# A change to a kernel

A Trainium2 kernel in Tile for eight cores. Each change is traced through the code before it is run; then its result is given, and at the end why.

## The inputs

From the reference program:

~~~python
D_MODEL = 1024
BATCH = 1
SEQ = 2048
DEPTH = 1
GRID_W = 64
CTX_LEN = 256
MLA_HEADS = 8
MLA_Q_RANK = 256
MLA_KV_RANK = 256
MLA_NOPE = 64
MLA_ROPE = 32
MLA_V = 64
MLA_SCALE = (MLA_NOPE + MLA_ROPE) ** -0.5
Q_BLOCK = 128
RET_HEADS = 4
RET_DK = 128
RET_DV = 128
RET_CHUNK = 128
D_FF = 2816
CONV_WIDTH = 3
ROPE_BASE = 10000.0
EPS = 1e-6
MLA_WIDTH = MLA_HEADS * MLA_V
RET_WIDTH = RET_HEADS * RET_DV
MIX_WIDTH = MLA_WIDTH + RET_WIDTH
IN_SIZES = (MLA_Q_RANK, MLA_KV_RANK, MLA_ROPE, RET_HEADS * RET_DK, RET_HEADS * RET_DK, RET_WIDTH, RET_WIDTH)
IN_SPLITS = tuple(int(v) for v in np.cumsum(IN_SIZES)[:-1])
IN_COLS = int(sum(IN_SIZES))
kernel_name = 'hybrid_mla_retention_dit_block'
_drawn_inputs = setup_float32
def setup_float32(seed: int = 0) -> dict:
    key = jax.random.key(0)
    ks = jax.random.split(key, 21)
    nrm = lambda k, shape, scale: jax.random.normal(k, shape, jnp.float32) * scale
    h = jnp.arange(RET_HEADS, dtype=jnp.float32)
    decay_init = jnp.log(-jnp.log(1.0 - 2.0 ** (-5.0 - h)))
    return {
        'x': nrm(ks[0], (BATCH, SEQ, D_MODEL), 1.0),
        'c': nrm(ks[1], (BATCH, D_MODEL), 1.0),
        'ctx': nrm(ks[2], (BATCH, CTX_LEN, D_MODEL), 1.0),
        'c_ctx': nrm(ks[3], (D_MODEL,), 1.0),
        'w_ada': nrm(ks[4], (DEPTH, D_MODEL, 6 * D_MODEL), 0.5 * D_MODEL ** -0.5),
        'b_ada': nrm(ks[5], (DEPTH, 6 * D_MODEL), 0.02),
        'g_norm1': 1.0 + nrm(ks[6], (DEPTH, D_MODEL), 0.02),
        'w_in': nrm(ks[7], (DEPTH, D_MODEL, IN_COLS), D_MODEL ** -0.5),
        'g_q': 1.0 + nrm(ks[8], (DEPTH, MLA_Q_RANK), 0.02),
        'w_uq': nrm(ks[9], (DEPTH, MLA_Q_RANK, MLA_HEADS * (MLA_NOPE + MLA_ROPE)), MLA_Q_RANK ** -0.5),
        'g_kv': 1.0 + nrm(ks[10], (DEPTH, MLA_KV_RANK), 0.02),
        'w_ukv': nrm(ks[11], (DEPTH, MLA_KV_RANK, MLA_HEADS * (MLA_NOPE + MLA_V)), MLA_KV_RANK ** -0.5),
        'ret_decay': decay_init[None, None, :] + nrm(ks[12], (DEPTH, 2, RET_HEADS), 0.05),
        'g_ret': 1.0 + nrm(ks[13], (DEPTH, RET_WIDTH), 0.02),
        'w_out': nrm(ks[14], (DEPTH, MIX_WIDTH, D_MODEL), MIX_WIDTH ** -0.5),
        'g_norm2': 1.0 + nrm(ks[15], (DEPTH, D_MODEL), 0.02),
        'w_up': nrm(ks[16], (DEPTH, D_MODEL, 2 * D_FF), D_MODEL ** -0.5),
        'conv_w': nrm(ks[17], (DEPTH, CONV_WIDTH, 2 * D_FF), CONV_WIDTH ** -0.5),
        'conv_b': nrm(ks[18], (DEPTH, 2 * D_FF), 0.02),
        'w_down': nrm(ks[19], (DEPTH, D_FF, D_MODEL), D_FF ** -0.5),
        'g_final': 1.0 + nrm(ks[20], (D_MODEL,), 0.02),
    }
def setup_float32(seed=0):
    import zlib
    import numpy as np
    out = dict(_drawn_inputs(seed))
    spreads = {}
    factors = {'ctx': 3.08,
     'c_ctx': 2.945,
     'g_norm1': 8.0,
     'g_q': 8.0,
     'w_uq': 3.984,
     'g_kv': 8.0,
     'g_ret': 8.0,
     'g_norm2': 8.0,
     'conv_b': 8.0,
     'g_final': 2.947}
    for name, (base, spread) in spreads.items():
        noise = np.random.default_rng([zlib.crc32(name.encode()), seed]).standard_normal(out[name].shape)
        drawn = base * np.exp(spread * noise) if base else spread * noise
        out[name] = __import__('jax').numpy.asarray(drawn.astype(out[name].dtype))
    for name, factor in factors.items():
        out[name] = (out[name] * factor).astype(out[name].dtype)
    return out
def setup_inputs():
    return {k: jnp.asarray(v).astype(jnp.bfloat16) for k, v in setup_float32(0).items()}
~~~

## The kernel

This version passes the check below. Parts that the changes do not touch are left out, as marked.

~~~python
import numpy as np
import ml_dtypes
import concourse.bass as bass
# ... lines 4 to 9 stand in the diff
ALU = mybir.AluOpType
AX = mybir.AxisListType
GROUPS = [list(range(8))]
EPS = 1e-6
MLA_SCALE = 96.0 ** -0.5
RET_SCALE = 128.0 ** -0.5
def input_shard_spec():
    ax = ("core_a", "core_b", "hbm")
    return {
# ... lines 19 to 50 left out
def kernel(tc, ins, outs):
    nc = tc.nc
    V, S, G, T, SY = nc.vector, nc.scalar, nc.gpsimd, nc.tensor, nc.sync
    pid = nc.partition_id()
# ... lines 55 to 61 left out
    with st:
        P = st.enter_context(tc.sbuf_pool(name="P", bufs=1))
        X = st.enter_context(tc.sbuf_pool(name="X", bufs=1))
        PS = st.enter_context(tc.psum_pool(name="PS", bufs=2))
# ... lines 66 to 71 left out
        def big(shape, dt=F32):
            return PS.tile(shape, dt, name="big", tag="big", bufs=2)
        def one(shape, dt=F32):
            return PS.tile(shape, dt, name="one", tag="one", bufs=2)
        w_in = xt([128, 8, 2592], BF, "w_in")
        w_ada1 = xt([128, 8, 256], BF, "w_ada1")
        w_ada2 = xt([128, 8, 512], BF, "w_ada2")
        hT = xt([128, 8, 256], BF, "hT")
        hcT = xt([128, 8, 256], BF, "hcT")
        xc = xt([128, 2, 1024], BF, "xc")
        w_uq = xt([128, 2, 768], BF, "w_uq")
        w_ukv = xt([128, 2, 8, 128], BF, "w_ukv")
        w_uo = xt([128, 2, 128], BF, "w_uo")
        w_cx = xt([128, 8, 192], BF, "w_cx")
        qk_s = xt([96, 8, 512], BF, "qk_s")
# ... lines 87 to 90 left out
        dtab = xt([128, 4, 384], BF, "dtab")
        xi = xt([128, 2, 4, 256], BF, "xi")
        rqk = xt([128, 2, 2, 512], BF, "rqk")
        rv = xt([128, 2, 512], BF, "rv")
        sg = xt([128, 2, 512], BF, "sg")
        kz = xt([128, 2, 2, 512], BF, "kz")
        Ssend = xt([128, 8, 2, 64], BF, "Ssend")
        Srecv = xt([128, 8, 2, 64], BF, "Srecv")
        Tst = xt([128, 8, 2, 64], F32, "Tst")
        Tsend = xt([128, 8, 2, 64], BF, "Tsend")
        Trecv = xt([128, 8, 2, 64], BF, "Trecv")
        assert xoff[0] <= 90112 + 39936, xoff
        late = {}
        def xo(shape, dt, name, offset):
            late[name] = X.tile(shape, dt, name=name, offset=offset)
            return late[name]
        ADA = 41472
        ident = P.tile([128, 128], BF, name="ident")
# ... lines 109 to 111 left out
        smB = P.tile([128, 128], BF, name="smB")
        smC = P.tile([128, 128], BF, name="smC")
        sT0 = P.tile([128, 16], F32, name="sT0")
        sTA = P.tile([128, 68], F32, name="sTA")
        sTB = P.tile([128, 88], F32, name="sTB")
        sTC = P.tile([128, 88], F32, name="sTC")
        gt1b = P.tile([128, 1024], BF, name="gt1b")
        gt2b = P.tile([128, 1024], BF, name="gt2b")
        gfb = P.tile([128, 1024], BF, name="gfb")
        modo1 = P.tile([128, 4], F32, name="modo1")
        moda1 = P.tile([128, 8, 4], F32, name="moda1")
        modo2 = P.tile([128, 4], F32, name="modo2")
        moda2 = P.tile([128, 8, 4], F32, name="moda2")
        mod2 = P.tile([128, 32], F32, name="mod2")
        SH = P.tile([128, 2, 8], F32, name="SH")
        AB = P.tile([128, 3, 8], F32, name="AB")
        gtb = P.tile([128, 16], BF, name="gtb")
        sil = P.tile([128, 16], F32, name="sil")
        silf = P.tile([128, 16], F32, name="silf")
        siluc = P.tile([128, 8, 2, 2], BF, name="siluc")
        neghalf = P.tile([128, 8], F32, name="neghalf")
        ones = P.tile([128, 1], BF, name="ones")
        lg = P.tile([128, 8], F32, name="lg")
        rdb = P.tile([128, 8], BF, name="rdb")
        grb = P.tile([128, 512], BF, name="grb")
# ... lines 137 to 139 left out
        QK = A2.tile([97, 8, 512], BF, name="QK")
        KTc = A2.tile([97, 256], BF, name="KTc")
        vs = A2.tile([128, 8, 2, 64], BF, name="vs")
        os_ = [A2.tile([128, 8, 64], BF, name="os%d" % t) for t in range(2)]
        or_ = [A2.tile([128, 8, 64], BF, name="or%d" % t) for t in range(2)]
        vr = A2.tile([128, 8, 2, 64], BF, name="vr")
        Vp = A2.tile([128, 18, 65], BF, name="Vp")
        oret = A2.tile([128, 2, 512], BF, name="oret")
        oT = A2.tile([128, 8, 256], BF, name="oT")
        def wt(shape, dt, tag, bufs=2):
            return A2.tile(shape, dt, name=tag, tag=tag, bufs=bufs)
# ... lines 151 to 153 left out
        S.activation(out=silf[:, 0:1], in_=neghalf[:, 0:1], func=ACT.Silu)
        S.dma_start(out=sm0[0:8, :], in_=ins["c"][0].rearrange("(a b) -> a b", b=128))
        S.dma_start(out=sm0[8:16, :], in_=ins["c_ctx"][:].rearrange("(a b) -> a b", b=128))
        wad = ins["w_ada"][0].rearrange("(k p) c -> p k c", p=128)
        SY.dma_start(out=x_sb[:], in_=ins["x"][0].rearrange("(t p) d -> p t d", p=128))
        SY.dma_start(out=w_ada1[:], in_=wad[:, :, bass.ds(256 * pid, 256)])
        win = ins["w_in"][0].rearrange("(k p) c -> p k c", p=128)
        SY.dma_start(out=w_in[:, :, 256:544], in_=win[:, :, 256:544])
        SY.dma_start(out=w_in[:, :, 0:256], in_=win[:, :, 0:256])
# ... lines 163 to 165 left out
        G.dma_start(out=smB[0:88, :], in_=cw[0:88])
        G.dma_start(out=smC[0:44, :], in_=cw[88:132])
        G.dma_start(out=smC[44:88, :], in_=ins["conv_b"][0].rearrange("(a b) -> a b", b=128))
        tp = one([128, 16], BF)
        T.transpose(tp[:], sm0[:], ident[0:16, 0:16])
        V.tensor_copy(out=sT0[:], in_=tp[:])
        S.activation(out=sil[:], in_=sT0[:], func=ACT.Silu)
        sv = sil[:].rearrange("p (v k) -> p k v", v=2)
        V.tensor_copy(out=siluc[:, :, 0, :], in_=sv)
        V.tensor_tensor(out=siluc[:, :, 1, :], in0=sv, in1=siluc[:, :, 0, :], op=ALU.subtract)
        pm = one([128, 2, 4])
        for j in range(2):
# ... lines 178 to 184 stand in the diff
        V.tensor_scalar(out=sTA[:, 8:16], in0=sTA[:, 8:16], scalar1=1.0, scalar2=None, op0=ALU.add)
        V.tensor_scalar(out=sTA[:, 32:40], in0=sTA[:, 32:40], scalar1=1.0, scalar2=None, op0=ALU.add)
        def rsqrt_cols(src, n, scale, tag, psum=False):
            r = wt([128, n], F32, tag + "r")
            t = wt([128, n], F32, tag + "m")
            V.tensor_scalar(out=t[:], in0=src, scalar1=scale, scalar2=EPS, op0=ALU.mult, op1=ALU.add)
            G.tensor_tensor(out=r[:], in0=t[:], in1=neghalf[:, 0:n], op=ALU.pow)
            return r
        def diag_T(src, tag):
            ss = wt([128, 2], F32, tag + "ss")
            for t in range(2):
                junk = wt([128, 1024], BF, "junk", 1)
                S.activation(out=junk[:], in_=src[:, t, :], func=ACT.Square, accum_out=ss[:, t:t + 1])
            r = rsqrt_cols(ss[:], 2, 1.0 / 1024, tag)
            rh = wt([128, 2], BF, tag + "h")
            rl = wt([128, 2], F32, tag + "l")
            V.tensor_copy(out=rh[:], in_=r[:])
            V.tensor_tensor(out=rl[:], in0=r[:], in1=rh[:], op=ALU.subtract)
            dg = wt([128, 2, 2, 128], BF, "dg", 1)
            for t in range(2):
                V.tensor_scalar(out=dg[:, t, 0, :], in0=ident[:], scalar1=r[:, t:t + 1], scalar2=None, op0=ALU.mult)
                V.tensor_scalar(out=dg[:, t, 1, :], in0=ident[:], scalar1=rl[:, t:t + 1], scalar2=None, op0=ALU.mult)
            halves = []
            for hf in range(2):
                ps = big([128, 4, 256])
                for k in range(4):
                    for t in range(2):
                        for e in range(2):
                            T.matmul(ps[:, k, t * 128:(t + 1) * 128], lhsT=src[:, t, (hf * 4 + k) * 128:(hf * 4 + k + 1) * 128], rhs=dg[:, t, e, :], start=(e == 0 and t == 0 and k % 2 == 0), stop=e == 1, skip_group_check=True)
                halves.append(ps)
            return halves
        def affine_T(halves, dst, a, b):
            for k in range(8):
                o = dst(k)
                i = halves[k // 4][:, k % 4, :]
                if k % 2 == 0:
                    S.activation(out=o, in_=i, func=ACT.Identity, scale=a(k), bias=b(k))
                else:
                    V.tensor_scalar(out=o, in0=i, scalar1=a(k), scalar2=b(k), op0=ALU.mult, op1=ALU.add)
# ... lines 224 to 230 left out
        V.tensor_copy(out=w_ukv[0:1, 0, 0, 0:1], in_=moda1[0:1, 0, 0:1])
        first = SY.dma_start(out=w_ukv[:], in_=ins["w_ukv"][0].rearrange("(k p) (h c) -> p k h c", p=128, c=128))
        with tc.issue_after(first.ins):
            SY.dma_start(out=ropem[:], in_=ropem_d[bass.ds(pid, 1)].rearrange("o p t f -> p (o t) f"))
            SY.dma_start(out=w_uq[:], in_=ins["w_uq"][0].rearrange("(k p) c -> p k c", p=128))
            SY.dma_start(out=w_in[:, :, 1056:1312], in_=win[:, :, 1056:1312])
            SY.dma_start(out=w_in[:, :, 1312:1568], in_=win[:, :, 1312:1568])
            SY.dma_start(out=rope[:], in_=rope_d[bass.ds(pid, 1)].rearrange("o p t f -> p (o t) f"))
            SY.dma_start(out=cst[:], in_=const_d[:])
            SY.dma_start(out=rdb[:], in_=ins["ret_decay"][0].rearrange("a b -> (a b)").partition_broadcast(128))
            for a in (1568, 1824):
                SY.dma_start(out=w_in[:, :, a:a + 256], in_=win[:, :, a:a + 256])
# ... lines 243 to 257 stand in the diff
            a = wt([128, n, f], dt, tag + "a", bufs)
            b = wt([128, n, f], dt, tag + "b", bufs)
            cb_ = cos.unsqueeze(1).to_broadcast([128, n, f])
            bv = b[:].rearrange("p n (g two w) -> p n g two w", g=g, two=2)
            xv = xin.rearrange("p n (g two w) -> p n g two w", g=g, two=2)
            sv_ = sin.rearrange("p (g two w) -> p g two w", g=g, two=2)
            def mul(o, i0, i1):
                if r is None:
                    V.tensor_tensor(out=o, in0=i0, in1=i1, op=ALU.mult)
# ... lines 267 to 283 left out
        def latents(i):
# ... lines 285 to 290 left out
            pss = PS.tile([128, 2], F32, name="pss", tag="m", bufs=1)
# ... lines 292 to 309 left out
        for t in range(2):
# ... lines 311 to 313 left out
                    T.matmul(pkv[:, 4 * n:4 * n + 4, :], lhsT=cT[:, 2 + k, t * 128:(t + 1) * 128], rhs=w_ukv[:, k, 4 * n:4 * n + 4, :], start=k == 0, stop=k == 1)
            S.activation(out=k_sb[:, t, :, 0:64], in_=pkv[:, :, 0:64], func=ACT.Identity, scale=rk_[:, t:t + 1])
            V.tensor_scalar(out=vs[:, :, t, :], in0=pkv[:, :, 64:128], scalar1=rk_[:, t:t + 1], scalar2=None, op0=ALU.mult)
            to_heads(k_sb, t, 256)
        for t in range(2):
            pq = big([128, 8, 128])
            for n in range(2):
                for k in range(2):
                    T.matmul(pq[:, 4 * n:4 * n + 4, 0:96], lhsT=cT[:, k, t * 128:(t + 1) * 128], rhs=w_uq[:, k, n * 384:(n + 1) * 384], start=k == 0, stop=k == 1)
# ... lines 323 to 330 stand in the diff
        V.tensor_scalar(out=lg[:], in0=lg[:], scalar1=-1.0, scalar2=None, op0=ALU.mult)
        zeta = wt([128, 2, 2, 4], F32, "zeta", 1)
        for dr in range(2):
            for t in range(2):
                c0 = 1280 + dr * 2 + t
                V.tensor_tensor(out=zeta[:, dr, t, :], in0=lg[:, dr * 4:dr * 4 + 4], in1=cst[:, c0:c0 + 1].to_broadcast([128, 4]), op=ALU.mult)
        S.activation(out=zeta[:], in_=zeta[:], func=ACT.Exp)
        zown = wt([128, 2, 2], F32, "zown", 1)
        gown = wt([128, 2], F32, "gown", 1)
        hown = pid // 2
        V.tensor_copy(out=zown[:].unsqueeze(3), in_=zeta[:, :, :, bass.ds(hown, 1)])
        V.tensor_copy(out=gown[:].unsqueeze(2), in_=lg[:].rearrange("p (d h) -> p d h", d=2)[:, :, bass.ds(hown, 1)])
        S.activation(out=gown[:], in_=gown[:], func=ACT.Exp, scale=256.0)
# ... lines 344 to 350 left out
        def proj(t, c0):
            pp = one([128, 512])
            for k in range(8):
                T.matmul(pp[:], lhsT=hT[:, k, t * 128:(t + 1) * 128], rhs=w_in[:, k, c0:c0 + 512], start=k == 0, stop=k == 7)
            return pp
        def rproj(qk, c0, cs):
            for t in range(2):
                pp = proj(t, c0)
                raw = wt([128, 512], BF, "raw")
                S.copy(out=raw[:], in_=pp[:])
                rope_apply(rqk[:, qk, t, :].rearrange("p (h d) -> p h d", h=4), raw[:].rearrange("p (h d) -> p h d", h=4),
                           rope[:, t, cs:cs + 128], rope[:, t, cs + 128:cs + 256], 4, 1, 64, "rr")
        rproj(1, 1056, 256)
        for t in range(2):
            pp = proj(t, 1568)
            S.copy(out=rv[:, t, :], in_=pp[:])
        for dr in range(2):
            for t in range(2):
                V.tensor_tensor(out=kz[:, dr, t, :].rearrange("p (h d) -> p h d", h=4), in0=rqk[:, 1, t, :].rearrange("p (h d) -> p h d", h=4),
                                in1=zeta[:, dr, t, :].unsqueeze(2).to_broadcast([128, 4, 128]), op=ALU.mult)
            pst = one([128, 512])
            for h in range(4):
# ... lines 373 to 516 stand in the diff
                lq = QK[0:96, 4 * (j % 2) + t, (j // 2) * 128:(j // 2) * 128 + 128]
                for c in range(2):
                    pb = big([128, 2, 512])
                    for n in range(2):
                        s0 = c * 4 + n * 2
                        T.matmul(pb[:, n, :], lhsT=lq, rhs=QK[0:96, s0:s0 + 2, 256:512], start=True, stop=True)
                    V.tensor_reduce(out=mx[:, t, c:c + 1], in_=pb[:], axis=AX.XY, op=ALU.max)
                pb = one([128, 512])
                T.matmul(pb[:, 0:256], lhsT=lq, rhs=KTc[0:96, :], start=True, stop=True)
                V.tensor_reduce(out=mx[:, t, 2:3], in_=pb[:, 0:256], axis=AX.X, op=ALU.max)
            nm = wt([128, 4], BF, "nm")
            V.tensor_reduce(out=nm[:], in_=mx[:], axis=AX.X, op=ALU.max, negate=True)
            pm = PS.tile([128, 512], F32, name="pmm", tag="m", bufs=1)
            for t in range(4):
                T.matmul(pm[:, t * 128:(t + 1) * 128], lhsT=nm[:, t:t + 1].to_broadcast([128, 128]), rhs=ident[:], start=True, stop=True)
            V.tensor_copy(out=QK[96:97, 4 * (j % 2):4 * (j % 2) + 4, (j // 2) * 128:(j // 2) * 128 + 128], in_=pm[96:97, :].rearrange("p (a b) -> p a b", a=4))
        def attend(j):
            po = PS.tile([128, 4, 65], F32, name="po", tag="o", bufs=1)
            rq = QK[0:97, 4 * (j % 2):4 * (j % 2) + 4, (j // 2) * 128:(j // 2) * 128 + 128]
            for kt in range(18):
                ps = one([128, 512])
                lk = QK[0:97, kt // 2, 256 + (kt % 2) * 128:384 + (kt % 2) * 128] if kt < 16 else KTc[0:97, (kt - 16) * 128:(kt - 15) * 128]
                T.matmul(ps[:], lhsT=lk, rhs=rq, start=True, stop=True)
# ... lines 540 to 556 stand in the diff
                T.transpose(pot[:, p, :], or_[t][:, 2 * p:2 * p + 2, :].rearrange("p a c -> p (a c)"), ident[:])
            V.tensor_copy(out=oT[:, 0:4, t * 128:(t + 1) * 128], in_=pot[:])
            pp = big([128, 2, 512])
            for n in range(2):
                T.matmul(pp[:, n, :], lhsT=ident[:], rhs=x_sb[:, t, n * 512:(n + 1) * 512], start=True, stop=False)
            for i, k in enumerate((4, 5, 6, 7, 0, 1, 2, 3)):
                for n in range(2):
                    T.matmul(pp[:, n, :], lhsT=oT[:, k, t * 128:(t + 1) * 128], rhs=w_o[:, k, n * 512:(n + 1) * 512], start=False, stop=i == 7)
            pf = pp[:].rearrange("p a b -> p (a b)")
# ... lines 566 to 579 stand in the diff
                    S.activation(out=o, in_=ps[:, k, :], func=ACT.Identity, scale=AB[:, 2, k:k + 1], bias=mod2[:, 8 + k:9 + k])
# ... lines 581 to 595 stand in the diff
        def w1(j):
            return sTB[:, 44 + j:45 + j]
        def w2(j):
# ... lines 599 to 605 stand in the diff
        A2s.close()
        B = st.enter_context(tc.sbuf_pool(name="B", bufs=2, reuse_waits="tile"))
        act = xo([128, 22, 256], BF, "act", 90112 + 28704)
        w_dn = B.tile([128, 22, 1024], BF, name="w_dn", bufs=1)
        wdn = ins["w_down"][0].rearrange("(k p) c -> p k c", p=128)
        V.tensor_copy(out=w_dn[0:1, 0, 0:1], in_=hal[0:1, 1, 0:1])
        first = SY.dma_start(out=w_dn[:, 0:2, :], in_=wdn[:, 0:2, :])
        with tc.issue_after(first.ins):
# ... lines 614 to 632 left out
        for j in range(22):
# ... lines 634 to 636 left out
            S.activation(out=sgm[:], in_=g[:], func=ACT.Silu)
            G.tensor_tensor(out=act[:, j, :], in0=a[:], in1=sgm[:], op=ALU.mult)
        gath = xo([128, 2, 8, 1024], BF, "gath", 0)
        oview = outs[0][0].rearrange("(r t p) d -> p t r d", t=2, p=128)
        for t in range(2):
            pd = big([128, 2, 512])
            for k in range(22):
                for n in range(2):
# ... lines 645 to 659 stand in the diff
~~~

## The check

Each version is built for the chip and then run in the instruction-level simulator with its race detector on. The run must end, and the outputs must be finite and agree with the reference within bounds. A version can fail by a data race, a semaphore race, a deadlock, NaN or inf, wrong values, a read of memory that it has not written, or a refusal by the build. The simulator fills memory that was never written with NaN and refuses most reads of bytes that still belong to an earlier tile. Tile gives a tile its slot at its first write; tiles of one tag take their slots in the order in which the code first writes them, while other ready work may be reordered; a deadlock over slots is found when the kernel is built.

## Change 1, to the kernel above

~~~diff
--- before.py
+++ after.py
@@ -4,6 +4,7 @@
 from concourse import mybir
 from concourse.masks import make_identity
 from concourse.kernels.custom_comms import mesh
+from concourse.libnrt import PhysicalAddress, get_dma_mask_from_physical, logical_to_physical_core_id
 BF = mybir.dt.bfloat16
 F32 = mybir.dt.float32
 ACT = mybir.ActivationFunctionType
@@ -178,7 +179,7 @@
             for k in range(8):
                 T.matmul(pm[:, j, :], lhsT=w_ada1[:, k, j * 128:(j + 1) * 128], rhs=siluc[:, k].rearrange("p h v -> p (h v)"), start=k == 0 and j == 0, stop=k == 7, skip_group_check=True)
         V.tensor_reduce(out=modo1[:].rearrange("p (j v) -> p j v", v=2), in_=pm[:].rearrange("p j (h v) -> p j v h", h=2), axis=AX.X, op=ALU.add)
-        mesh.tile_mesh_allgather_device(tc, moda1[:], modo1[:], "R p f -> S p R f", replica_groups=GROUPS)
+        mesh.tile_mesh_allgather_device(tc, moda1[:], modo1[:], "R p f -> S p R f", replica_groups=GROUPS, stream="x1")
         tp = one([128, 68], BF)
         T.transpose(tp[:], smA[0:68, :], ident[0:68, 0:68])
         V.tensor_copy(out=sTA[:], in_=tp[:])
@@ -243,15 +244,6 @@
             SY.dma_start(out=xc[:], in_=ins["ctx"][0].rearrange("(t p) d -> p t d", p=128))
             for a in (544, 800):
                 SY.dma_start(out=w_in[:, :, a:a + 256], in_=win[:, :, a:a + 256])
-            SY.dma_start(out=w_cx[:, :, 0:128], in_=win[:, :, bass.ds(1056 + 128 * (pid // 2), 128)])
-            SY.dma_start(out=w_cx[:, :, 128:192], in_=win[:, :, bass.ds(1568 + 64 * pid, 64)])
-            SY.dma_start(out=w_uo[:], in_=ins["w_ukv"][0].rearrange("(k p) c -> p k c", p=128)[:, :, bass.ds(128 * pid, 128)])
-            for a in (2080, 2336):
-                SY.dma_start(out=w_in[:, :, a:a + 256], in_=win[:, :, a:a + 256])
-            SY.dma_start(out=grb[:], in_=ins["g_ret"][0].partition_broadcast(128))
-            SY.dma_start(out=w_ada2[:, 0:4], in_=wad[:, 0:4, bass.ds(2048 + 512 * pid, 512)])
-            SY.dma_start(out=w_ada2[:, 4:8], in_=wad[:, 4:8, bass.ds(2048 + 512 * pid, 512)])
-            SY.dma_start(out=gfb[:], in_=ins["g_final"][:].partition_broadcast(128))
         def rope_apply(out, xin, cos, sin, n, g, w, tag, dt=BF, r=None):
             f = g * 2 * w
             bufs = 2 if n * f < 512 else 1
@@ -323,8 +315,16 @@
             S.activation(out=q_sb[:, t, :, 0:64], in_=pq[:, :, 0:64], func=ACT.Identity, scale=rq_[:, t:t + 1])
             rope_apply(q_sb[:, t, :, 64:96], pq[:, :, 64:96], ropem[:, t, 0:32], ropem[:, t, 32:64], 8, 2, 8, "qr", F32, rq_[:, t:t + 1])
             to_heads(q_sb, t, 0)
-        mesh.tile_mesh_alltoall_device(tc, QK[0:96], qk_s[:], replica_groups=GROUPS)
-        mesh.tile_mesh_alltoall_device(tc, vr[:].rearrange("p s t c -> p s (t c)"), vs[:].rearrange("p s t c -> p s (t c)"), replica_groups=GROUPS)
+        mesh.tile_mesh_alltoall_device(tc, QK[0:96], qk_s[:], replica_groups=GROUPS, stream="x2")
+        mesh.tile_mesh_alltoall_device(tc, vr[:].rearrange("p s t c -> p s (t c)"), vs[:].rearrange("p s t c -> p s (t c)"), replica_groups=GROUPS, stream="x3")
+        V.tensor_copy(out=w_in[0:1, 0, 2080:2081], in_=QK[0:1, 0, 0:1])
+        first = SY.dma_start(out=w_in[:, :, 2080:2336], in_=win[:, :, 2080:2336])
+        with tc.issue_after(first.ins):
+            SY.dma_start(out=w_in[:, :, 2336:2592], in_=win[:, :, 2336:2592])
+            SY.dma_start(out=grb[:], in_=ins["g_ret"][0].partition_broadcast(128))
+            SY.dma_start(out=w_ada2[:, 0:4], in_=wad[:, 0:4, bass.ds(2048 + 512 * pid, 512)])
+            SY.dma_start(out=w_ada2[:, 4:8], in_=wad[:, 4:8, bass.ds(2048 + 512 * pid, 512)])
+            SY.dma_start(out=gfb[:], in_=ins["g_final"][:].partition_broadcast(128))
         V.memset(QK[96:97, :, 256:512], 1.0)
         V.memset(KTc[96:97, :], 1.0)
         S.activation(out=lg[:], in_=rdb[:], func=ACT.Exp)
@@ -373,144 +373,7 @@
                 for t in range(2):
                     T.matmul(pst[:, h * 128:(h + 1) * 128], lhsT=kz[:, dr, t, h * 128:(h + 1) * 128], rhs=rv[:, t, h * 128:(h + 1) * 128], start=t == 0 and h == 0, stop=t == 1, skip_group_check=True)
             S.copy(out=Ssend[:, :, dr, :], in_=pst[:].rearrange("p (s c) -> p s c", c=64))
-        mesh.tile_mesh_alltoall_device(tc, Srecv[:].rearrange("p s d c -> p s (d c)"), Ssend[:].rearrange("p s d c -> p s (d c)"), replica_groups=GROUPS)
-        xch = diag_T(xc, "nx")
-        affine_T(xch, lambda k: hcT[:, k, :], lambda k: AB[:, 1, k:k + 1], lambda k: SH[:, 1, k:k + 1])
-        cTc = wt([128, 2, 256], BF, "cTc", 1)
-        sqc = wt([128, 2, 256], BF, "sqc", 1)
-        kc_sb = wt([128, 2, 96], BF, "kc_sb", 1)
-        vc = wt([128, 2, 64], BF, "vc", 1)
-        kcz = wt([128, 2, 2, 128], BF, "kcz", 1)
-        pcc = one([128, 2, 256])
-        for j in range(2):
-            for k in range(8):
-                T.matmul(pcc[:, j, :], lhsT=w_in[:, k, 256 + j * 128:384 + j * 128], rhs=hcT[:, k, :], start=k == 0 and j == 0, stop=k == 7, skip_group_check=True)
-            S.activation(out=sqc[:, j, :], in_=pcc[:, j, :], func=ACT.Square)
-            V.tensor_scalar(out=cTc[:, j, :], in0=pcc[:, j, :], scalar1=sTA[:, 66 + j:67 + j], scalar2=None, op0=ALU.mult)
-        pss = PS.tile([128, 2], F32, name="pss", tag="m", bufs=1)
-        for t in range(2):
-            for j in range(2):
-                T.matmul(pss[:, t:t + 1], lhsT=sqc[:, j, t * 128:(t + 1) * 128], rhs=ones[:], start=j == 0 and t == 0, stop=j == 1, skip_group_check=True)
-        rc_ = rsqrt_cols(pss[:], 2, 1.0 / 256, "cc", True)
-        pb = one([128, 2, 256])
-        for t in range(2):
-            for k in range(8):
-                T.matmul(pb[:, t, 0:32], lhsT=hcT[:, k, t * 128:(t + 1) * 128], rhs=w_in[:, k, 512:544], start=k == 0 and t == 0, stop=k == 7, skip_group_check=True)
-            for k in range(8):
-                T.matmul(pb[:, t, 32:224], lhsT=hcT[:, k, t * 128:(t + 1) * 128], rhs=w_cx[:, k, :], start=False, stop=k == 7, skip_group_check=True)
-        V.tensor_copy(out=kc_sb[:, :, 64:96], in_=pb[:, :, 0:32])
-        S.copy(out=vc[:], in_=pb[:, :, 160:224])
-        for dr in range(2):
-            for t in range(2):
-                V.tensor_scalar(out=kcz[:, dr, t, :], in0=pb[:, t, 32:160], scalar1=zown[:, dr, t:t + 1], scalar2=None, op0=ALU.mult)
-        pv = one([128, 2, 128])
-        for t in range(2):
-            for k in range(2):
-                T.matmul(pv[:, t, :], lhsT=cTc[:, k, t * 128:(t + 1) * 128], rhs=w_uo[:, k, :], start=k == 0 and t == 0, stop=k == 1, skip_group_check=True)
-            S.activation(out=kc_sb[:, t, 0:64], in_=pv[:, t, 0:64], func=ACT.Identity, scale=rc_[:, t:t + 1])
-            V.tensor_scalar(out=Vp[:, 16 + t, 0:64], in0=pv[:, t, 64:128], scalar1=rc_[:, t:t + 1], scalar2=None, op0=ALU.mult)
-        pkt = one([128, 2, 128], BF)
-        for t in range(2):
-            T.transpose(pkt[0:96, t, :], kc_sb[:, t, :], ident[:])
-        V.tensor_copy(out=KTc[0:96, :].rearrange("p (t c) -> p t c", t=2), in_=pkt[0:96])
-        V.memset(Vp[:, :, 64:65], 1.0)
-        V.tensor_copy(out=Vp[:, 0:16, 0:64], in_=vr[:].rearrange("p r t c -> p (r t) c"))
-        pst = PS.tile([128, 2, 64], F32, name="pst", tag="m", bufs=1)
-        for dr in range(2):
-            for t in range(2):
-                T.matmul(pst[:, dr, :], lhsT=kcz[:, dr, t, :], rhs=vc[:, t, :], start=t == 0 and dr == 0, stop=t == 1, skip_group_check=True)
-        V.tensor_copy(out=Tst[:, 0, 0, :], in_=pst[:, 0, :])
-        V.tensor_copy(out=Tst[:, 7, 1, :], in_=pst[:, 1, :])
-        for c in range(7):
-            V.scalar_tensor_tensor(out=Tst[:, c + 1, 0, :], in0=Tst[:, c, 0, :], scalar=gown[:, 0:1], in1=Srecv[:, c, 0, :], op0=ALU.mult, op1=ALU.add)
-            V.scalar_tensor_tensor(out=Tst[:, 6 - c, 1, :], in0=Tst[:, 7 - c, 1, :], scalar=gown[:, 1:2], in1=Srecv[:, 7 - c, 1, :], op0=ALU.mult, op1=ALU.add)
-        S.copy(out=Tsend[:], in_=Tst[:])
-        mesh.tile_mesh_alltoall_device(tc, Trecv[:].rearrange("p s d c -> p s (d c)"), Tsend[:].rearrange("p s d c -> p s (d c)"), replica_groups=GROUPS)
-        pm = PS.tile([128, 4, 2], F32, name="pm2", tag="m", bufs=1)
-        for j in range(4):
-            for k in range(8):
-                T.matmul(pm[:, j, :], lhsT=w_ada2[:, k, j * 128:(j + 1) * 128], rhs=siluc[:, k, :, 0], start=k == 0 and j == 0, stop=k == 7, skip_group_check=True)
-        V.tensor_reduce(out=modo2[:], in_=pm[:], axis=AX.X, op=ALU.add)
-        mesh.tile_mesh_allgather_device(tc, moda2[:], modo2[:], "R p f -> S p R f", replica_groups=GROUPS)
-        V.tensor_tensor(out=mod2[:], in0=moda2[:].rearrange("p r j -> p (r j)"), in1=sTA[:, 16:48], op=ALU.add)
-        V.tensor_tensor(out=AB[:, 2, :], in0=mod2[:, 16:24], in1=sTA[:, 56:64], op=ALU.mult)
-        V.tensor_copy(out=gtb[:, 0:8], in_=mod2[:, 0:8])
-        V.tensor_copy(out=gtb[:, 8:16], in_=mod2[:, 24:32])
-        rproj(0, 544, 0)
-        for t in range(2):
-            pp = proj(t, 2080)
-            sgt = wt([128, 512], BF, "raw")
-            S.activation(out=sgt[:], in_=pp[:], func=ACT.Silu)
-            V.tensor_tensor(out=sg[:, t, :], in0=sgt[:], in1=grb[:], op=ALU.mult)
-        qkT = xo([128, 8, 256], BF, "qkT", ADA)
-        qx = xo([128, 2, 4, 256], BF, "qx", ADA + 4096)
-        attd = xo([128, 4, 2, 256], BF, "attd", ADA + 8192)
-        for t in range(2):
-            ptr = one([128, 8, 128], BF)
-            for qk in range(2):
-                for h in range(4):
-                    T.transpose(ptr[:, qk * 4 + h, :], rqk[:, qk, t, h * 128:(h + 1) * 128], ident[:])
-            S.copy(out=qkT[:, :, t * 128:(t + 1) * 128], in_=ptr[:])
-        for dr in range(2):
-            V.tensor_tensor(out=qx[:, dr], in0=qkT[:, 0:4, :], in1=xi[:, dr], op=ALU.mult)
-        for h in range(4):
-            pat = one([128, 2, 256])
-            for k in range(2):
-                T.matmul(pat[:, k, :], lhsT=qkT[:, 4 + h, k * 128:(k + 1) * 128], rhs=qkT[:, h, :], start=True, stop=True)
-            for k in range(2):
-                V.tensor_tensor(out=attd[:, h, k, :], in0=pat[:, k, :], in1=dtab[:, h, (1 - k) * 128:(3 - k) * 128], op=ALU.mult)
-        for t in range(2):
-            py = one([128, 4, 128])
-            for h in range(4):
-                for k in range(2):
-                    T.matmul(py[:, h, :], lhsT=attd[:, h, k, t * 128:(t + 1) * 128], rhs=rv[:, k, h * 128:(h + 1) * 128], start=k == 0 and h == 0, stop=False, skip_group_check=True)
-                for dr in range(2):
-                    T.matmul(py[:, h, :], lhsT=qx[:, dr, h, t * 128:(t + 1) * 128], rhs=Trecv[:, 2 * h:2 * h + 2, dr, :], start=False, stop=dr == 1, skip_group_check=True)
-            bst = wt([128, 4, 6], F32, "bst")
-            mv = wt([128, 4, 2], F32, "mv")
-            for h in range(4):
-                V.bn_stats(out=bst[:, h, :], in_=py[:, h, :])
-                V.bn_aggr(out=mv[:, h, :], in_=bst[:, h, :])
-            r = rsqrt_cols(mv[:, :, 1], 4, 1.0, "gn")
-            nb = wt([128, 4], F32, "nb")
-            V.scalar_tensor_tensor(out=nb[:], in0=mv[:, :, 0], scalar=-1.0, in1=r[:], op0=ALU.mult, op1=ALU.mult)
-            yn = wt([128, 4, 128], BF, "yn")
-            for h in range(4):
-                S.activation(out=yn[:, h, :], in_=py[:, h, :], func=ACT.Identity, scale=r[:, h:h + 1], bias=nb[:, h:h + 1])
-            V.tensor_tensor(out=oret[:, t, :], in0=yn[:].rearrange("p h d -> p (h d)"), in1=sg[:, t, :], op=ALU.mult)
-            pot = one([128, 4, 128], BF)
-            for h in range(4):
-                T.transpose(pot[:, h, :], oret[:, t, h * 128:(h + 1) * 128], ident[:])
-            V.tensor_copy(out=oT[:, 4:8, t * 128:(t + 1) * 128], in_=pot[:])
-        w_o = xo([128, 8, 1024], BF, "w_o", 90112)
-        wup = ins["w_up"][0].rearrange("(k p) c -> p k c", p=128)
-        w_up = [None] * 22
-        order = []
-        for i in range(22):
-            j = (i // 2) + 11 * (i % 2)
-            w_up[j] = xo([128, 8, 256], BF, "w_up%d" % j, i * 4096)
-            order.append(j)
-        V.tensor_copy(out=w_up[0][0:1, 0, 0:1], in_=Trecv[0:1, 0, 0, 0:1])
-        first = SY.dma_start(out=w_up[0][:], in_=wup[:, :, 0:256])
-        wov = ins["w_out"][0].rearrange("(k p) c -> p k c", p=128)
-        with tc.issue_after(first.ins):
-            for i, j in enumerate(order):
-                if i == 12:
-                    for q in range(4):
-                        SY.dma_start(out=w_o[:, 2 * q:2 * q + 2], in_=wov[:, 2 * q:2 * q + 2])
-                if i > 0:
-                    SY.dma_start(out=w_up[j][:], in_=wup[:, :, j * 256:(j + 1) * 256])
-        for (src, dst) in ((smB, sTB), (smC, sTC)):
-            tp = one([128, 88], BF)
-            T.transpose(tp[:], src[0:88, :], ident[0:88, 0:88])
-            V.tensor_copy(out=dst[:], in_=tp[:])
-        for g, dst in ((0, gt1b), (1, gt2b)):
-            pg = big([128, 8, 128])
-            for k in range(8):
-                T.matmul(pg[:, k, :], lhsT=gtb[:, g * 8 + k:g * 8 + k + 1].to_broadcast([128, 128]), rhs=ident[:], start=True, stop=True)
-            S.copy(out=dst[:], in_=pg[:].rearrange("p k c -> p (k c)"))
-        for k in range(8):
-            V.tensor_tensor(out=w_o[:, k, :], in0=w_o[:, k, :], in1=gt1b[:], op=ALU.mult)
+        mesh.tile_mesh_alltoall_device(tc, Srecv[:].rearrange("p s d c -> p s (d c)"), Ssend[:].rearrange("p s d c -> p s (d c)"), replica_groups=GROUPS, stream="x4")
         def maxpass(j):
             mx = wt([128, 4, 3], F32, "mx")
             for t in range(4):
@@ -540,17 +403,138 @@
                 pt = wt([128, 512], BF, "pt", 4)
                 S.activation(out=pt[:], in_=ps[:], func=ACT.Exp, scale=MLA_SCALE)
                 for t in range(4):
-                    T.matmul(po[:, t, :], lhsT=pt[:, t * 128:(t + 1) * 128], rhs=Vp[:, kt, :], start=(kt == 0 and t == 0), stop=kt == 17, skip_group_check=True)
+                    last = T.matmul(po[:, t, :], lhsT=pt[:, t * 128:(t + 1) * 128], rhs=Vp[:, kt, :], start=(kt == 0 and t == 0), stop=kt == 17, skip_group_check=True)
             rc = wt([128, 4], F32, "rc")
             V.reciprocal(out=rc[:], in_=po[:, :, 64])
             V.tensor_tensor(out=os_[j // 2][:, 4 * (j % 2):4 * (j % 2) + 4], in0=po[:, :, 0:64], in1=rc[:].unsqueeze(2).to_broadcast([128, 4, 64]), op=ALU.mult)
-        xn = xo([128, 2, 1024], F32, "xn", 90112 + 16384)
-        h2T = xo([128, 8, 258], BF, "h2T", 90112 + 24576)
+            return last
+        V.tensor_copy(out=w_uo[:], in_=w_ukv[:, :, bass.ds(pid, 1), :].rearrange("p k o c -> p k (o c)"))
+        V.tensor_copy(out=w_cx[:, :, 0:128], in_=w_in[:, :, bass.ds(1056 + 128 * (pid // 2), 128)])
+        V.tensor_copy(out=w_cx[:, :, 128:192], in_=w_in[:, :, bass.ds(1568 + 64 * pid, 64)])
+        xch = diag_T(xc, "nx")
+        affine_T(xch, lambda k: hcT[:, k, :], lambda k: AB[:, 1, k:k + 1], lambda k: SH[:, 1, k:k + 1])
+        cTc = wt([128, 2, 256], BF, "cTc", 1)
+        sqc = wt([128, 2, 256], BF, "sqc", 1)
+        kc_sb = wt([128, 2, 96], BF, "kc_sb", 1)
+        vc = wt([128, 2, 64], BF, "vc", 1)
+        kcz = wt([128, 2, 2, 128], BF, "kcz", 1)
+        pcc = one([128, 2, 256])
+        for j in range(2):
+            for k in range(8):
+                T.matmul(pcc[:, j, :], lhsT=w_in[:, k, 256 + j * 128:384 + j * 128], rhs=hcT[:, k, :], start=k == 0 and j == 0, stop=k == 7, skip_group_check=True)
+            S.activation(out=sqc[:, j, :], in_=pcc[:, j, :], func=ACT.Square)
+            V.tensor_scalar(out=cTc[:, j, :], in0=pcc[:, j, :], scalar1=sTA[:, 66 + j:67 + j], scalar2=None, op0=ALU.mult)
+        pss = PS.tile([128, 2], F32, name="pss", tag="m", bufs=1)
+        for t in range(2):
+            for j in range(2):
+                T.matmul(pss[:, t:t + 1], lhsT=sqc[:, j, t * 128:(t + 1) * 128], rhs=ones[:], start=j == 0 and t == 0, stop=j == 1, skip_group_check=True)
+        rc_ = rsqrt_cols(pss[:], 2, 1.0 / 256, "cc", True)
+        pb = one([128, 2, 256])
+        for t in range(2):
+            for k in range(8):
+                T.matmul(pb[:, t, 0:32], lhsT=hcT[:, k, t * 128:(t + 1) * 128], rhs=w_in[:, k, 512:544], start=k == 0 and t == 0, stop=k == 7, skip_group_check=True)
+            for k in range(8):
+                T.matmul(pb[:, t, 32:224], lhsT=hcT[:, k, t * 128:(t + 1) * 128], rhs=w_cx[:, k, :], start=False, stop=k == 7, skip_group_check=True)
+        V.tensor_copy(out=kc_sb[:, :, 64:96], in_=pb[:, :, 0:32])
+        S.copy(out=vc[:], in_=pb[:, :, 160:224])
+        for dr in range(2):
+            for t in range(2):
+                V.tensor_scalar(out=kcz[:, dr, t, :], in0=pb[:, t, 32:160], scalar1=zown[:, dr, t:t + 1], scalar2=None, op0=ALU.mult)
+        pv = one([128, 2, 128])
+        for t in range(2):
+            for k in range(2):
+                T.matmul(pv[:, t, :], lhsT=cTc[:, k, t * 128:(t + 1) * 128], rhs=w_uo[:, k, :], start=k == 0 and t == 0, stop=k == 1, skip_group_check=True)
+            S.activation(out=kc_sb[:, t, 0:64], in_=pv[:, t, 0:64], func=ACT.Identity, scale=rc_[:, t:t + 1])
+            V.tensor_scalar(out=Vp[:, 16 + t, 0:64], in0=pv[:, t, 64:128], scalar1=rc_[:, t:t + 1], scalar2=None, op0=ALU.mult)
+        pkt = one([128, 2, 128], BF)
+        for t in range(2):
+            T.transpose(pkt[0:96, t, :], kc_sb[:, t, :], ident[:])
+        V.tensor_copy(out=KTc[0:96, :].rearrange("p (t c) -> p t c", t=2), in_=pkt[0:96])
+        V.memset(Vp[:, :, 64:65], 1.0)
+        V.tensor_copy(out=Vp[:, 0:16, 0:64], in_=vr[:].rearrange("p r t c -> p (r t) c"))
+        pst = PS.tile([128, 2, 64], F32, name="pst", tag="m", bufs=1)
+        for dr in range(2):
+            for t in range(2):
+                T.matmul(pst[:, dr, :], lhsT=kcz[:, dr, t, :], rhs=vc[:, t, :], start=t == 0 and dr == 0, stop=t == 1, skip_group_check=True)
+        maxpass(0)
+        V.tensor_copy(out=Tst[:, 0, 0, :], in_=pst[:, 0, :])
+        V.tensor_copy(out=Tst[:, 7, 1, :], in_=pst[:, 1, :])
+        for c in range(7):
+            V.scalar_tensor_tensor(out=Tst[:, c + 1, 0, :], in0=Tst[:, c, 0, :], scalar=gown[:, 0:1], in1=Srecv[:, c, 0, :], op0=ALU.mult, op1=ALU.add)
+            V.scalar_tensor_tensor(out=Tst[:, 6 - c, 1, :], in0=Tst[:, 7 - c, 1, :], scalar=gown[:, 1:2], in1=Srecv[:, 7 - c, 1, :], op0=ALU.mult, op1=ALU.add)
+        S.copy(out=Tsend[:], in_=Tst[:])
+        mesh.tile_mesh_alltoall_device(tc, Trecv[:].rearrange("p s d c -> p s (d c)"), Tsend[:].rearrange("p s d c -> p s (d c)"), replica_groups=GROUPS, stream="x5")
+        pm = PS.tile([128, 4, 2], F32, name="pm2", tag="m", bufs=1)
+        for j in range(4):
+            for k in range(8):
+                T.matmul(pm[:, j, :], lhsT=w_ada2[:, k, j * 128:(j + 1) * 128], rhs=siluc[:, k, :, 0], start=k == 0 and j == 0, stop=k == 7, skip_group_check=True)
+        V.tensor_reduce(out=modo2[:], in_=pm[:], axis=AX.X, op=ALU.add)
+        mesh.tile_mesh_allgather_device(tc, moda2[:], modo2[:], "R p f -> S p R f", replica_groups=GROUPS, stream="x0")
+        V.tensor_tensor(out=mod2[:], in0=moda2[:].rearrange("p r j -> p (r j)"), in1=sTA[:, 16:48], op=ALU.add)
+        V.tensor_tensor(out=AB[:, 2, :], in0=mod2[:, 16:24], in1=sTA[:, 56:64], op=ALU.mult)
+        V.tensor_copy(out=gtb[:, 0:8], in_=mod2[:, 0:8])
+        V.tensor_copy(out=gtb[:, 8:16], in_=mod2[:, 24:32])
+        rproj(0, 544, 0)
+        for t in range(2):
+            pp = proj(t, 2080)
+            sgt = wt([128, 512], BF, "raw")
+            S.activation(out=sgt[:], in_=pp[:], func=ACT.Silu)
+            V.tensor_tensor(out=sg[:, t, :], in0=sgt[:], in1=grb[:], op=ALU.mult)
+        qkT = xo([128, 8, 256], BF, "qkT", ADA)
+        qx = xo([128, 2, 4, 256], BF, "qx", ADA + 4096)
+        attd = xo([128, 4, 2, 256], BF, "attd", ADA + 8192)
+        for t in range(2):
+            ptr = one([128, 8, 128], BF)
+            for qk in range(2):
+                for h in range(4):
+                    T.transpose(ptr[:, qk * 4 + h, :], rqk[:, qk, t, h * 128:(h + 1) * 128], ident[:])
+            S.copy(out=qkT[:, :, t * 128:(t + 1) * 128], in_=ptr[:])
+        for dr in range(2):
+            V.tensor_tensor(out=qx[:, dr], in0=qkT[:, 0:4, :], in1=xi[:, dr], op=ALU.mult)
+        for h in range(4):
+            pat = one([128, 2, 256])
+            for k in range(2):
+                T.matmul(pat[:, k, :], lhsT=qkT[:, 4 + h, k * 128:(k + 1) * 128], rhs=qkT[:, h, :], start=True, stop=True)
+            for k in range(2):
+                V.tensor_tensor(out=attd[:, h, k, :], in0=pat[:, k, :], in1=dtab[:, h, (1 - k) * 128:(3 - k) * 128], op=ALU.mult)
+        for (src, dst) in ((smB, sTB), (smC, sTC)):
+            tp = one([128, 88], BF)
+            T.transpose(tp[:], src[0:88, :], ident[0:88, 0:88])
+            V.tensor_copy(out=dst[:], in_=tp[:])
+        for g, dst in ((0, gt1b), (1, gt2b)):
+            pg = big([128, 8, 128])
+            for k in range(8):
+                T.matmul(pg[:, k, :], lhsT=gtb[:, g * 8 + k:g * 8 + k + 1].to_broadcast([128, 128]), rhs=ident[:], start=True, stop=True)
+            S.copy(out=dst[:], in_=pg[:].rearrange("p k c -> p (k c)"))
         hs = P.tile([128, 8, 2], BF, name="hs")
         hal = P.tile([128, 10, 16], BF, name="hal")
         V.memset(hal[:], 0.0)
+        def ret_out():
+            for t in range(2):
+                py = one([128, 4, 128])
+                for h in range(4):
+                    for k in range(2):
+                        T.matmul(py[:, h, :], lhsT=attd[:, h, k, t * 128:(t + 1) * 128], rhs=rv[:, k, h * 128:(h + 1) * 128], start=k == 0 and h == 0, stop=False, skip_group_check=True)
+                    for dr in range(2):
+                        T.matmul(py[:, h, :], lhsT=qx[:, dr, h, t * 128:(t + 1) * 128], rhs=Trecv[:, 2 * h:2 * h + 2, dr, :], start=False, stop=dr == 1, skip_group_check=True)
+                bst = wt([128, 4, 6], F32, "bst")
+                mv = wt([128, 4, 2], F32, "mv")
+                for h in range(4):
+                    V.bn_stats(out=bst[:, h, :], in_=py[:, h, :])
+                    V.bn_aggr(out=mv[:, h, :], in_=bst[:, h, :])
+                r = rsqrt_cols(mv[:, :, 1], 4, 1.0, "gn")
+                nb = wt([128, 4], F32, "nb")
+                V.scalar_tensor_tensor(out=nb[:], in0=mv[:, :, 0], scalar=-1.0, in1=r[:], op0=ALU.mult, op1=ALU.mult)
+                yn = wt([128, 4, 128], BF, "yn")
+                for h in range(4):
+                    S.activation(out=yn[:, h, :], in_=py[:, h, :], func=ACT.Identity, scale=r[:, h:h + 1], bias=nb[:, h:h + 1])
+                V.tensor_tensor(out=oret[:, t, :], in0=yn[:].rearrange("p h d -> p (h d)"), in1=sg[:, t, :], op=ALU.mult)
+                pot = one([128, 4, 128], BF)
+                for h in range(4):
+                    T.transpose(pot[:, h, :], oret[:, t, h * 128:(h + 1) * 128], ident[:])
+                V.tensor_copy(out=oT[:, 4:8, t * 128:(t + 1) * 128], in_=pot[:])
         def exchange_o(t):
-            mesh.tile_mesh_alltoall_device(tc, or_[t][:], os_[t][:], replica_groups=GROUPS)
+            mesh.tile_mesh_alltoall_device(tc, or_[t][:], os_[t][:], replica_groups=GROUPS, stream="o%d" % t)
         def oproj(t):
             pot = one([128, 4, 128], BF)
             for p in range(4):
@@ -566,14 +550,14 @@
             ss = wt([128, 1], F32, "n2ss")
             junk = wt([128, 1024], BF, "junk", 1)
             S.activation(out=junk[:], in_=pf, func=ACT.Square, accum_out=ss[:])
-            V.tensor_copy(out=xn[:, t, :], in_=pf)
+            xb = wt([128, 1024], BF, "xh", 1)
+            V.tensor_copy(out=xb[:], in_=pf)
             r = rsqrt_cols(ss[:], 1, 1.0 / 1024, "n2")
-            xh = wt([128, 1024], BF, "xh", 2)
-            S.activation(out=xh[:, 0:512], in_=pf[:, 0:512], func=ACT.Identity, scale=r[:, 0:1])
-            V.tensor_scalar(out=xh[:, 512:1024], in0=xn[:, t, 512:1024], scalar1=r[:, 0:1], scalar2=None, op0=ALU.mult)
-            ps = one([128, 8, 128], BF)
-            for k in range(8):
-                T.transpose(ps[:, k, :], xh[:, k * 128:(k + 1) * 128], ident[:])
+            dg = wt([128, 128], BF, "dg2", 1)
+            V.tensor_scalar(out=dg[:], in0=ident[:], scalar1=r[:, 0:1], scalar2=None, op0=ALU.mult)
+            ps = big([128, 8, 128])
+            for k in range(8):
+                T.matmul(ps[:, k, :], lhsT=xb[:, k * 128:(k + 1) * 128], rhs=dg[:], start=True, stop=True)
             for k in range(8):
                 o = h2T[:, k, 1 + t * 128:129 + t * 128]
                 if k % 2 == 0:
@@ -581,15 +565,42 @@
                 else:
                     V.tensor_scalar(out=o, in0=ps[:, k, :], scalar1=AB[:, 2, k:k + 1], scalar2=mod2[:, 8 + k:9 + k], op0=ALU.mult, op1=ALU.add)
             V.tensor_copy(out=hs[:, :, t:t + 1], in_=h2T[:, :, 1 + t * 255:2 + t * 255])
-        maxpass(0)
-        for j in range(4):
-            if j < 3:
-                maxpass(j + 1)
-            attend(j)
-            if j % 2 == 1:
-                exchange_o(j // 2)
-            if j == 2:
-                oproj(0)
+            S.copy(out=xn[:, t, :], in_=pf)
+        maxpass(1)
+        last = attend(0)
+        with tc.issue_after(last.ins):
+            ret_out()
+        w_o = xo([128, 8, 1024], BF, "w_o", 90112)
+        wup = ins["w_up"][0].rearrange("(k p) c -> p k c", p=128)
+        w_up = [None] * 22
+        order = []
+        for i in range(22):
+            j = (i // 2) + 11 * (i % 2)
+            w_up[j] = xo([128, 8, 256], BF, "w_up%d" % j, i * 4096)
+            order.append(j)
+        V.tensor_copy(out=w_up[0][0:1, 0, 0:1], in_=Trecv[0:1, 0, 0, 0:1])
+        first = SY.dma_start(out=w_up[0][:], in_=wup[:, :, 0:256])
+        wov = ins["w_out"][0].rearrange("(k p) c -> p k c", p=128)
+        with tc.issue_after(first.ins):
+            for i, j in enumerate(order):
+                if i == 12:
+                    for q in range(4):
+                        SY.dma_start(out=w_o[:, 2 * q:2 * q + 2], in_=wov[:, 2 * q:2 * q + 2])
+                if i > 0:
+                    SY.dma_start(out=w_up[j][:], in_=wup[:, :, j * 256:(j + 1) * 256])
+        xn = xo([128, 2, 1024], F32, "xn", 90112 + 16384)
+        h2T = xo([128, 8, 258], BF, "h2T", 90112 + 24576)
+        maxpass(2)
+        attend(1)
+        exchange_o(0)
+        for k in range(8):
+            G.tensor_tensor(out=w_o[:, k, :], in0=w_o[:, k, :], in1=gt1b[:], op=ALU.mult)
+        maxpass(3)
+        last = attend(2)
+        with tc.issue_after(last.ins):
+            oproj(0)
+        attend(3)
+        exchange_o(1)
         oproj(1)
         def w0(j):
             return sTB[:, j:j + 1]
@@ -599,7 +610,7 @@
             return sTC[:, j:j + 1]
         def cb(j):
             return sTC[:, 44 + j:45 + j]
-        mesh.tile_mesh_allgather_device(tc, hal[:, 1:9, :], hs[:].rearrange("p k v -> p (k v)"), "R p f -> S p R f", replica_groups=GROUPS)
+        mesh.tile_mesh_allgather_device(tc, hal[:, 1:9, :], hs[:].rearrange("p k v -> p (k v)"), "R p f -> S p R f", replica_groups=GROUPS, stream="x2")
         hv = hal[:].rearrange("p r (k v) -> p r k v", v=2)
         V.tensor_copy(out=h2T[:, :, 0:1], in_=hv[:, bass.ds(pid, 1), :, 1].rearrange("p o k -> p k o"))
         V.tensor_copy(out=h2T[:, :, 257:258], in_=hv[:, bass.ds(pid + 2, 1), :, 0].rearrange("p o k -> p k o"))
@@ -645,15 +656,36 @@
                     T.matmul(pd[:, n, :], lhsT=act[:, k, t * 128:(t + 1) * 128], rhs=w_dn[:, k, n * 512:(n + 1) * 512], start=k == 0, stop=k == 21)
             f1 = xo([128, 1024], F32, "f1%d" % t, 32768 + t * 8192)
             xf = xo([128, 1024], F32, "xf%d" % t, 36864 + t * 8192)
-            V.tensor_tensor(out=f1[:], in0=pd[:].rearrange("p a b -> p (a b)"), in1=gt2b[:], op=ALU.mult)
-            V.tensor_tensor(out=xf[:], in0=f1[:], in1=xn[:, t, :], op=ALU.add)
-            fs = B.tile([128, 1], F32, name="fs", tag="fs", bufs=2)
-            S.activation(out=f1[:], in_=xf[:], func=ACT.Square, accum_out=fs[:])
+            pdf = pd[:].rearrange("p a b -> p (a b)")
+            fs = B.tile([128, 2], F32, name="fs", tag="fs", bufs=2)
+            for hf in range(2):
+                c_ = slice(hf * 512, hf * 512 + 512)
+                V.tensor_tensor(out=f1[:, c_], in0=pdf[:, c_], in1=gt2b[:, c_], op=ALU.mult)
+                V.tensor_tensor(out=xf[:, c_], in0=f1[:, c_], in1=xn[:, t, c_], op=ALU.add)
+                S.activation(out=f1[:, c_], in_=xf[:, c_], func=ACT.Square, accum_out=fs[:, hf:hf + 1])
             fm = B.tile([128, 1], F32, name="fm", tag="fm", bufs=2)
             fr = B.tile([128, 1], F32, name="fr", tag="fr", bufs=2)
-            V.tensor_scalar(out=fm[:], in0=fs[:], scalar1=1.0 / 1024, scalar2=EPS, op0=ALU.mult, op1=ALU.add)
+            V.tensor_tensor(out=fm[:], in0=fs[:, 0:1], in1=fs[:, 1:2], op=ALU.add)
+            V.tensor_scalar(out=fm[:], in0=fm[:], scalar1=1.0 / 1024, scalar2=EPS, op0=ALU.mult, op1=ALU.add)
             G.tensor_tensor(out=fr[:], in0=fm[:], in1=neghalf[:, 0:1], op=ALU.pow)
             fo = xo([128, 1024], BF, "fo%d" % t, 49152 + t * 2048)
             V.scalar_tensor_tensor(out=fo[:], in0=xf[:], scalar=fr[:, 0:1], in1=gfb[:], op0=ALU.mult, op1=ALU.mult)
-            mesh.tile_mesh_allgather_device(tc, gath[:, t], fo[:], "R p f -> S p R f", replica_groups=GROUPS)
-            SY.dma_start(out=oview[:, t], in_=gath[:, t])
+            with tc.collective(replica_groups=GROUPS, shared_outs=[gath[:]], sems=1, stream="f%d" % t) as cc:
+                (recv,) = cc.sems
+                for arm in tc.SwitchCoreId([mybir.EngineType.Pool], n=128):
+                    rank = arm.logical % 8
+                    home = logical_to_physical_core_id(arm.logical - rank, arm.node_id_4, trn_type="TRN2")
+                    tgt = PhysicalAddress.from_phys(home)
+                    if rank != 0:
+                        cc.remote_dma(gath[:, t, rank, :], fo[:], remote_sem=recv, pid=tgt.pnc, routing_id=tgt.rid,
+                                      dma_engine_mask=get_dma_mask_from_physical(arm.pa.phys, home))
+                    else:
+                        cc.wait_entry_barrier(synchronizes=[gath[:, t]])
+                        total = 0
+                        for r_ in range(1, 8):
+                            src = logical_to_physical_core_id(arm.logical + r_, arm.node_id_4, trn_type="TRN2")
+                            total += bin(get_dma_mask_from_physical(src, home)).count("1")
+                        cc.wait_inc(recv, total, acquire=[gath[:, t]])
+            SY.dma_start(out=oview[:, t, 0], in_=fo[:])
+            for r_ in range(1, 8):
+                (SY if r_ % 2 else S).dma_start(out=oview[:, t, r_], in_=gath[:, t, r_])
~~~

### Trace

1. Hunks in order.
 - The import adds three address helpers.
 - The `moda1` allgather gets `stream="x1"`.
 - The SY list loses `w_cx`, `w_uo`, the last 512 columns of `w_in`, `grb`, `w_ada2` and `gfb`.
 - The `QK` and `vr` alltoalls get streams x2 and x3. A marker copy into `w_in` then gates the dropped loads, except `w_cx` and `w_uo`.
 - The context, state and modulation code moves below `attend`. `w_cx` and `w_uo` become VectorE copies, and `maxpass(0)` moves in among this code.
 - Retention output becomes `ret_out`, and `w_up`/`w_o` move behind it.
 - `oproj` uses `xb`, `dg2` and a `big` PSUM tile, and `xn` is copied by ScalarE.
 - The attention order is unrolled, and `w_o` is scaled on GpSimd.
 - The `hal` allgather reuses stream x2.
 - The tail is split into halves, and the final allgather becomes a gather to rank 0.

2. Do the new on-chip copies carry the same bytes? For pid 7, `1056 + 128 * (pid // 2)` is 1440, ending at 1568; `1568 + 64 * pid` is 2016, ending at 2080. The retained loads starting at 1056, 1312, 1568 and 1824 fill 1056 to 2080 before the copies. `w_ukv[:, :, bass.ds(pid, 1), :]` is head pid, the 128 columns at 128*pid that the old DMA fetched. The shapes are [128,2,128], [128,8,128] and [128,8,64]. All are SBUF to SBUF with one input each. The values agree.

3. Can the gated loads form a cycle? The marker copy reads `QK[0:1, 0, 0:1]`, which the x2 alltoall writes from `qk_s`. `qk_s` comes from q and k, which need `w_uq`, `w_ukv` and `w_in` below 544, all loaded earlier on SY. A dynamic read of `w_in` may also wait for columns 2080 to 2592. That load waits only for QK, so no edge returns. `proj(t, 2080)`, `grb` and `w_ada2` are read later in code, after their writers. No cycle is found.

4. Tag "m" has one buffer. `pst` is written, then `maxpass(0)` allocates `pmm`, and the code reads `pst` only after that. Must `pmm` wait for readers placed behind it? Yes: its first matmul waits for `V.tensor_copy(out=Tst[:, 0, 0, :], in_=pst[:, 0, :])` and its twin. Those copies depend only on the `pst` matmuls, not on `pmm`, and they claim no slot of tag "m". Other ready work may be reordered, so they can run before the VectorE copy that reads `pmm`. The next user, `pm2`, comes after both. The slot order is pst, pmm, pm2, and it is feasible.

5. PSUM and `oproj`. `big` is 4096 bytes times 2, which is 4 banks; `one` is 2 banks; "m" and "o" are one each. That makes 8. The new `ps = big([128, 8, 128])` is 8*128*4 = 4096 bytes, so the size is unchanged. In `oproj(0)`, `pp` and `ps` hold both slots. `ps` needs `xb` and `dg`, both computed without any further `big` tile. `pp` is released after `S.copy(out=xn[:, t, :], in_=pf)`, and `oproj(1)` can then take a slot. Each `ps` matmul is a complete group with `start=True`; the Trainium skill's PSUM page says that clears bits and not data, so finished neighbours in the bank survive.

6. Value of that matmul: `xb[:, k*128:...]` transposed times diag(r) gives x[token, d]*r[token] at [d, token]. `r` and x are rounded to bf16, about 2^-9 each. The old path rounded the product instead. The error grows slightly and stays finite. `xb` is [128,1024] bf16 with bufs 1 instead of 2, which frees 2048 bytes; `dg2` takes 256.

7. Overlay order in X. `w_in` takes 41472 bytes, `w_ada1` ends at 45568 and `w_ada2` at 53760. `qkT` sits at 41472, `qx` at 45568 and `attd` at 49664 to 53760. `w_up` at i = 10 covers 40960 to 45056; i = 13 covers 53248 to 57344 and so touches `attd` and `hT`. Would moving `ret_out` later let `w_up` overwrite its inputs? The call `ret_out()` is traced before `w_up` is created, and `proj`, `qkT` and the context reads precede it too. Those writes therefore wait for their release. `xn`, `h2T` and `w_o` are assigned before the first call of `oproj`, so the closures resolve.

8. `last` is the final matmul of `attend`, and `issue_after(last.ins)` places only later TensorE work behind it. For `one`, first writes run attend(0), `ret_out`, `maxpass(2)`, which is the same order as on TensorE. `oproj(0)` behind attend(2) waits for `exchange_o(0)`, which every core issues after attend(1). No core needs a peer's later step in order to send it.

9. `w_o` scaling on GpSimd has operands `w_o` and `gt1b`, both in SBUF. The skill's ban concerns PSUM, so it does not apply here. `gt1b` is filled earlier by `S.copy`, and the `w_o` DMAs precede in code. The reader in `oproj` comes afterwards in code.

10. Reuse of stream x2: the `hal` gather needs `hs` from both `oproj` calls, which need attention, which needs the first x2 result on that core. A fast peer cannot finish `oproj` without every core's `os_`, and each core's `os_` itself follows its own receipt of QK. The two uses are separated by data.

11. Tail arithmetic. For hf = 0 and 1 the slices are 0:512 and 512:1024. `fs[:, hf:hf + 1]` gets one sum each, and `fm` adds them before the 1/1024 scale. The square overwrites only the `f1` half already consumed by `xf`. This matches the single sum.

12. Final gather. Ranks 1 to 7 run `cc.remote_dma(gath[:, t, rank, :], fo[:], ...)` towards `home`; rank 0 runs `cc.wait_entry_barrier` and `cc.wait_inc(recv, total, ...)`. `total` sums the bit counts of the same mask function over r_ = 1..7 with the same (source, home) pair, so sender and receiver counts correspond. Streams f0 and f1 separate the two trips. Are senders held until home has stopped reading `w_up` at bytes 0 to 32768? The sender arm prints no wait; whether `remote_dma` takes the entry signal itself is not printed. `shared_outs=[gath[:]]` declares the destination, so readiness is at least tied to it.

13. What do ranks 1 to 7 read? Each runs `oview[:, t, r_]` from `gath[:, t, r_]`, yet no remote DMA targets a core other than home. On rank 3, for example, those bytes still physically hold `w_up` data: written and finite, but not the gathered rows. Their `oview[:, t, 0]` also receives their own `fo`. On home, slot 0 comes from `fo` and slots 1 to 7 are received before `acquire=[gath[:, t]]` lets the output DMA go, so its output is complete. Whether the outputs of other cores are compared, and whether declaring `gath` as shared output counts as taking over the bytes there, no printed line decides.

14. Weighing. The moved sections close on data order, slots and values. The riskiest new access is the `gath` read. On home it closes with `cc.wait_inc(recv, total, acquire=[gath[:, t]])`. On the other cores it remains open, as a stale-tile read first or as wrong output if those copies are compared. The gather is built throughout around a single home, which fits an output taken from that core. The forecast is a pass with a substantial reservation for that read.

Verdict before the run: it passes the check (chance of passing: 62 in 100).

### Result

The version read memory that it had not written, or went out of bounds.

~~~text
concourse.bass_interp.WorkerFailure: Worker process crashed during simulation: 2 (exit code 1)
Worker 2 raised RuntimeError: Attempt to read data for sbuf tensor gath_2930 (id: 426) accessed memory that's potentially conflicting with
- w_up11_1350 (line 106, id: 174)
~~~

## Why change 1 failed

Another version passed the same check. Against the failing version:

~~~diff
--- before.py
+++ after.py
@@ -686,6 +686,7 @@
                             src = logical_to_physical_core_id(arm.logical + r_, arm.node_id_4, trn_type="TRN2")
                             total += bin(get_dma_mask_from_physical(src, home)).count("1")
                         cc.wait_inc(recv, total, acquire=[gath[:, t]])
-            SY.dma_start(out=oview[:, t, 0], in_=fo[:])
-            for r_ in range(1, 8):
-                (SY if r_ % 2 else S).dma_start(out=oview[:, t, r_], in_=gath[:, t, r_])
+            with tc.If(pid == 0):
+                SY.dma_start(out=oview[:, t, 0], in_=fo[:])
+                for r_ in range(1, 8):
+                    SY.dma_start(out=oview[:, t, r_], in_=gath[:, t, r_])
~~~

On worker 2, taken as rank 1, `gath` is read but never filled. `for r_ in range(1, 8):` issues `in_=gath[:, t, r_]` on every core. The only writer is `cc.remote_dma(gath[:, t, rank, :], fo[:], ...)`, and its target comes from `home`, the physical core of rank 0.

By the code's sizes, `gath` starts at offset 0 and each slot takes 2048 bytes per partition. With `i * 4096` and `order`, `w_up11` is i = 1, bytes 4096 to 8192: slots 2 and 3 of t = 0. The read is likely slot 2, the first even `r_`, issued on `S`. On this core those bytes still belong to `w_up11`, and the message refuses the read. The deciding rule is the check's own: most reads of bytes that still belong to an earlier tile are refused. The count does not save it: `cc.wait_inc` in the rank 0 arm only gates later accesses by a count and puts no data on another core.

`with tc.If(pid == 0):` limits all reads to the core that receives; that cures the fault. Moving even slots from `S` to `SY` is incidental. A chip would export `w_up` bytes as rows on cores 1 to 7 (not run); whether that harms the result turns on whose output counts, which is not printed.

The trace in hindsight. Step 13 reached the place and left it open. It quoted `oview[:, t, r_]` from `gath[:, t, r_]`, found that no remote DMA targets another core, named rank 3's bytes as `w_up` data, and then held that no printed line decides. The stated check decides: it refuses most reads of bytes that still belong to an earlier tile, whether or not that core's output is compared. The only loophole offered was that `shared_outs=[gath[:]]` might transfer ownership. That was speculation; the declaration writes nothing on ranks 1 to 7.

The question of which core is compared was the wrong one, since the read fails before any comparison. Step 14 therefore weighed a certain stale read as a reservation. Working out i = 1 to bytes 4096 to 8192 against slot size 2048 would have named `w_up11` before the run.

Step 12's "readiness is at least tied to it" also rests on a declaration alone, but the passing version keeps that gather unchanged, so the runs show no fault there. The layout in step 7 recounts correctly.

To carry over. When an all-core gather becomes a gather to one core, check that every later read of the receive buffer is limited to that core, because elsewhere an overlaid buffer still belongs to the tile that was there before.
